# Attention phase: re-cut of the probability-times-value products over the steps, new order of work in the sample step, and full unrolling of the head loop

A Trainium2 kernel in raw Bass, reviewed for correctness before it was run.

## The reference

~~~python
import math
import jax, jax.numpy as jnp
from jax import lax
import numpy as np
D_MODEL = 1024
BATCH = 1
SEQ = 2048
DEPTH = 2
DEC_BATCH = 1
DEC_SEQ = 256
PAST_LEN = 128
N_MIXERS = 2
N_ATTN_LAYERS = (DEPTH + 1) // 2
N_FNET_LAYERS = DEPTH // 2
DA_HEADS = 8
DA_HEAD_DIM = D_MODEL // DA_HEADS // 2
DA_V_DIM = 2 * DA_HEAD_DIM
FN_GROUPS = 8
FN_GROUP_DIM = D_MODEL // FN_GROUPS
Q_BLOCK = 128
EPS = 1e-6
SUBLN_EPS = 1e-5
LAMBDA_STD = 0.1
kernel_name = "diffattn_fnet_interleaved_encoder"
def lambda_init_fn(layer_idx):
    return 0.8 - 0.6 * math.exp(-0.3 * layer_idx)
def rmsnorm(x, g, eps=EPS):
    xf = x.astype(jnp.float32)
    xf = xf * lax.rsqrt(jnp.mean(xf * xf, axis=-1, keepdims=True) + eps)
    return (xf * g.astype(jnp.float32)).astype(x.dtype)
def alibi_slopes(n_heads):
    return 2.0 ** (-(8.0 / n_heads) * jnp.arange(1, n_heads + 1, dtype=jnp.float32))
def diff_attn_branch(h, w_in, w_out, lq1, lk1, lq2, lk2, subln_g, lam_init):
    B, S, D = h.shape
    H, d = DA_HEADS, DA_HEAD_DIM
    proj = h @ w_in
    q, k, v, z = jnp.split(proj, 4, axis=-1)
    q = q.reshape(B, S, H, 2, d).transpose(0, 2, 3, 1, 4)
    k = k.reshape(B, S, H, 2, d).transpose(0, 2, 3, 1, 4)
    v = v.reshape(B, S, H, DA_V_DIM).transpose(0, 2, 1, 3)
    f32 = jnp.float32
    lam = (jnp.exp(jnp.sum(lq1.astype(f32) * lk1.astype(f32)))
           - jnp.exp(jnp.sum(lq2.astype(f32) * lk2.astype(f32))) + lam_init)
    slopes = alibi_slopes(H)
    kpos = jnp.arange(S, dtype=f32)
    scale = d ** -0.5
    def block(start):
        qb = lax.dynamic_slice_in_dim(q, start, Q_BLOCK, axis=3)
        s = jnp.einsum('bhmqd,bhmkd->bhmqk', qb, k,
                       preferred_element_type=f32) * scale
        qpos = start.astype(f32) + jnp.arange(Q_BLOCK, dtype=f32)
        dist = jnp.abs(qpos[:, None] - kpos[None, :])
        s = s - (slopes[:, None, None] * dist)[None, :, None]
        p = jax.nn.softmax(s, axis=-1)
        pd = p[:, :, 0] - lam * p[:, :, 1]
        return jnp.einsum('bhqk,bhkv->bhqv', pd.astype(v.dtype), v)
    starts = jnp.arange(S // Q_BLOCK, dtype=jnp.int32) * Q_BLOCK
    o = lax.map(block, starts)
    o = o.transpose(1, 0, 3, 2, 4).reshape(B, S, H, DA_V_DIM)
    o = rmsnorm(o, subln_g, SUBLN_EPS) * (1.0 - lam_init)
    o = o.reshape(B, S, D) * jax.nn.silu(z)
    return o @ w_out
def fourier_branch(h, w_in, w_out):
    B, S, D = h.shape
    u, z = jnp.split(h @ w_in, 2, axis=-1)
    ug = u.astype(jnp.float32).reshape(B, S, FN_GROUPS, FN_GROUP_DIM)
    f = jnp.fft.fft2(ug, axes=(1, 3), norm="ortho").real
    f = f.reshape(B, S, D).astype(h.dtype)
    return (f * jax.nn.silu(z)) @ w_out
def trunk(x, attn_norm, attn_w_in, attn_lambda_q1, attn_lambda_k1, attn_lambda_q2,
          attn_lambda_k2, attn_subln, attn_w_out, fnet_norm, fnet_w_in, fnet_w_out, final_norm):
    for i in range(DEPTH):
        j = i // N_MIXERS
        if i % N_MIXERS == 0:
            h = rmsnorm(x, attn_norm[j])
            x = x + diff_attn_branch(h, attn_w_in[j], attn_w_out[j], attn_lambda_q1[j],
                                     attn_lambda_k1[j], attn_lambda_q2[j], attn_lambda_k2[j],
                                     attn_subln[j], lambda_init_fn(i))
        else:
            h = rmsnorm(x, fnet_norm[j])
            x = x + fourier_branch(h, fnet_w_in[j], fnet_w_out[j])
    return rmsnorm(x, final_norm)
def setup_inputs(seed: int = 0) -> dict:
    key = jax.random.key(seed)
    ks = jax.random.split(key, 16)
    D = D_MODEL
    na, nf = N_ATTN_LAYERS, N_FNET_LAYERS
    nrm = jax.random.normal
    return {
        "x_prompt": nrm(ks[0], (BATCH, SEQ, D), jnp.float32),
        "x_sample": nrm(ks[1], (DEC_BATCH, DEC_SEQ, D), jnp.float32),
        "attn_norm": 1.0 + 0.01 * nrm(ks[2], (na, D), jnp.float32),
        "attn_w_in": nrm(ks[3], (na, D, 4 * D), jnp.float32) * D ** -0.5,
        "attn_lambda_q1": LAMBDA_STD * nrm(ks[4], (na, DA_HEAD_DIM), jnp.float32),
        "attn_lambda_k1": LAMBDA_STD * nrm(ks[5], (na, DA_HEAD_DIM), jnp.float32),
        "attn_lambda_q2": LAMBDA_STD * nrm(ks[6], (na, DA_HEAD_DIM), jnp.float32),
        "attn_lambda_k2": LAMBDA_STD * nrm(ks[7], (na, DA_HEAD_DIM), jnp.float32),
        "attn_subln": 1.0 + 0.01 * nrm(ks[8], (na, DA_V_DIM), jnp.float32),
        "attn_w_out": nrm(ks[9], (na, D, D), jnp.float32) * D ** -0.5,
        "fnet_norm": 1.0 + 0.01 * nrm(ks[10], (nf, D), jnp.float32),
        "fnet_w_in": nrm(ks[11], (nf, D, 2 * D), jnp.float32) * D ** -0.5,
        "fnet_w_out": nrm(ks[12], (nf, D, D), jnp.float32) * D ** -0.5,
        "final_norm": 1.0 + 0.01 * nrm(ks[13], (D,), jnp.float32),
    }
def reference(x_prompt, x_sample, attn_norm, attn_w_in, attn_lambda_q1, attn_lambda_k1,
              attn_lambda_q2, attn_lambda_k2, attn_subln, attn_w_out, fnet_norm, fnet_w_in,
              fnet_w_out, final_norm):
    y_prompt = trunk(x_prompt, attn_norm, attn_w_in, attn_lambda_q1, attn_lambda_k1,
                     attn_lambda_q2, attn_lambda_k2, attn_subln, attn_w_out, fnet_norm,
                     fnet_w_in, fnet_w_out, final_norm)
    y_sample = trunk(x_sample, attn_norm, attn_w_in, attn_lambda_q1, attn_lambda_k1,
                     attn_lambda_q2, attn_lambda_k2, attn_subln, attn_w_out, fnet_norm,
                     fnet_w_in, fnet_w_out, final_norm)
    return (y_prompt, y_sample)
_drawn_inputs = setup_inputs
def setup_inputs(seed=0):
    import zlib
    import numpy as np
    out = dict(_drawn_inputs(seed))
    spreads = {}
    factors = {'attn_norm': 5.878,
     'attn_lambda_k1': 3.78,
     'attn_lambda_q2': 3.988,
     'attn_subln': 8.0,
     'fnet_norm': 8.0,
     'final_norm': 5.483}
    for name, (base, spread) in spreads.items():
        noise = np.random.default_rng([zlib.crc32(name.encode()), seed]).standard_normal(out[name].shape)
        drawn = base * np.exp(spread * noise) if base else spread * noise
        out[name] = __import__('jax').numpy.asarray(drawn.astype(out[name].dtype))
    for name, factor in factors.items():
        out[name] = (out[name] * factor).astype(out[name].dtype)
    return out
~~~

## The kernel before

This version passed the check below.

Parts that the change does not touch are left out, as marked.

~~~python
import math
from contextlib import ExitStack
import numpy as np
import concourse.bass as bass
from concourse import mybir
F32 = mybir.dt.float32
F32R = mybir.dt.float32r
ALU = mybir.AluOpType
ACT = mybir.ActivationFunctionType
AX_X = mybir.AxisListType.X
P = 128
D = 1024
KB = D // P
S_PROMPT, S_SAMPLE = 2048, 256
T = S_PROMPT + S_SAMPLE
HEADS = 8
HD = 64
GROUP = 512
GROUPS = [(t, min(GROUP, T - t)) for t in range(0, T, GROUP)]
NG = len(GROUPS)
NT = T // P
EPS = 1e-6
SUBLN_EPS = 1e-5
LAM_INIT = 0.8 - 0.6 * math.exp(-0.3 * 0)
SCALE = HD ** -0.5
ALIBI = 32
def wait(eng, sem, value):
    if not (isinstance(value, int) and value <= 0):
        eng.wait_ge(sem, value)
def hold(eng, held, sem, value):
    eng.wait_ge(sem, value)
    eng.sem_inc(held, 1)
def f32(ap):
    return ap.bitcast(F32)
class Memory:
# ... lines 36 to 40 left out
    def sb(self, name, shape, dt=F32):
        return self.stack.enter_context(self.nc.sbuf_tensor(f"{self.tag}_{name}", shape, dt))
    def ps(self, name, shape, dt=F32):
        return self.stack.enter_context(self.nc.psum_tensor(f"{self.tag}_{name}", shape, dt))
    def sem(self, name):
        self.sems.append(self.nc.alloc_semaphore(f"{self.tag}_{name}"))
# ... lines 47 to 50 left out
ARENA = 29696
KIB = 1024
class Arena:
    def __init__(self, nc, stack):
        self.nc = nc
        self.base = (nc.sbuf_base + 31) // 32 * 32
        self.fence = stack.enter_context(nc.sbuf_tensor("arena", [P, ARENA // 4], F32))
# ... lines 58 to 66 left out
def attend_ahead(b, qk_hi, qk_lo, consts):
    S, PAIR = S_PROMPT, 2 * P
# ... lines 69 to 125 left out
COLS = 3 * P
T_PAIR = 2 * COLS
SPANS = T // T_PAIR
W_PAIRS = 2 * HEADS
QUADS = SPANS * W_PAIRS
HALF_K = KB // 2
def project_quads(nc, tag, w_dram, norm_dram, sections, x_cols, copies, arena, ahead):
    SETS = 7
    RING = 10
    BANKS = 6
    FUSED = 8
    SUMMED = (0, 2, 4, 5, 6)
    TILES = ("c21", "c12", "c11", "c22")
    SPLITS = sum(n for n, kind, _ in sections if kind == "split") // 2
    with ExitStack() as stack:
# ... lines 141 to 220 left out
        READY = (0, 1, 2, 3, 0)
# ... lines 222 to 227 left out
        NEEDS = (2, 4, 6, 8, 6, 6, 8)
# ... lines 229 to 233 left out
        LAST = SETS * QUADS
        DONE = (1, 4, 7, 8)
        def wait_tile(eng, n, k):
            if n < W_PAIRS:
                eng.wait_ge(scaled, 4 * n + k + 1)
            else:
                eng.wait_ge(fused, FUSED * n + DONE[k])
        with nc.Block() as block:
            @block.sync
            def _(sp):
# ... lines 244 to 300 left out
            def _(pool):
                def weight_sum(s):
                    n, i = divmod(s, SETS)
                    if n >= QUADS or i not in SUMMED:
                        return
                    pool.wait_ge(raw_in[n % 2], 16 * (n // 2 + 1))
# ... lines 307 to 618 left out
def attend(nc, qk_hi, qk_lo, v_dram, o_dram, consts, lam_vectors, copies, first, rows, subln, ahead, ahead_branch, ahead_gate):
    S, NB = S_PROMPT, S_PROMPT // P
    PAIR = 2 * P
    NP = NB // 2
    NC = NB // 4
    HALF = 2 * GROUP
    RING = 3
    STEPS = NB + 1
    SAMPLE = NB
    SHORT, T0 = S_SAMPLE, S_PROMPT
    SCORES = 4 * NB + 2
    OUTS = NP + 1
    assert SCORES % RING == 0
    with ExitStack() as stack:
        m = Memory(nc, stack, "pa")
# ... lines 634 to 639 left out
        vt = m.sb("vt", [P, T])
        vv = m.sb("vv", [P, NB + 2, P])
        p0 = m.sb("p0", [P, 4, S])
        p1 = m.sb("p1", [P, 2, S])
        wt = m.sb("wt", [P, 2, NB, PAIR])
        o_out = m.sb("o_out", [P, 2, PAIR])
        half_max = m.sb("half_max", [P, 2, 2, 2])
# ... lines 647 to 674 left out
        squared, summed, rooted = m.sem("squared"), m.sem("summed"), m.sem("rooted")
        inverted, normalised, gated = m.sem("inverted"), m.sem("normalised"), m.sem("gated")
        k_in = [[m.sem(f"k_in{s}{n}") for n in range(2)] for s in range(2)]
        q_in = [m.sem(f"q_in{n}") for n in range(2)]
        sample_in = m.sem("sample_in")
        v_in = m.sem("v_in")
        scores = m.sem("scores")
        halves_max = m.sem("halves_max")
        maxima = m.sem("maxima")
        exps = m.sem("exps")
        row_sums = m.sem("row_sums")
        inverses = m.sem("inverses")
        p1_scaled = m.sem("p1_scaled")
        weights, weights_rest = m.sem("weights"), m.sem("weights_rest")
        p1_rest, p0_rest, pool_rest = m.sem("p1_rest"), m.sem("p0_rest"), m.sem("pool_rest")
        turns = m.sem("turns")
        turned_out = m.sem("turned_out")
        pair_done = m.sem("pair_done")
        o_copied = m.sem("o_copied")
        o_stored = [m.sem(f"o_stored{n}") for n in range(2)]
        short_stored = m.sem("short_stored")
        copied = m.sem("copied")
        pool_held, sp_held = m.sem("pool_held"), m.sem("sp_held")
        lam = load_lambda(m, m.sem("lam_in"))
        order = []
        for t in range(STEPS):
            order += [(t, "w", c) for c in range(1 if t == 1 else NC)]
            order += [(t, "v", t - 1)] if 1 <= t <= NC + 1 else []
        UNITS = len(order)
        place = {x: n for n, x in enumerate(order)}
        SKIPPED = NC + 1
        def unit(h, t, kind, c):
            return UNITS * h + place[(t, kind, c)] - SKIPPED
        def turned_block(t):
            return (t - 2) % STEPS
        QUARTERS = {4: (2, 2, 2, 1), 5: (2, 2, 2, 1), 6: (2, 2, 2, 2), 7: (2, 2, 2, 1), 8: (3, 2, 2, 1), 9: (2, 2, 2, 1),
                    10: (2, 2, 2, 2), 11: (2, 2, 2, 2), 12: (2, 2, 2, 2), 13: (2, 2, 2, 2), 14: (2, 2, 2, 2), 15: (2, 2, 2, 1),
                    16: (3, 2, 3, 3), 0: (2, 2, 2, 2), 1: (2, 2, 2, 2), 2: (2, 2, 1, 1), 3: (2, 2, 1, 1)}
        BLOCKS = {q: sum(sizes) for q, sizes in QUARTERS.items()}
        stream = [(g, k) for g in range(NP) for k in range(NB)] + [(NP, 0), (NP, 1)]
        products_of, out_of, copied_at, begun = {}, {}, {}, 0
        for q, n in BLOCKS.items():
            taken = [(g, k, 1 if q < 4 else 0) for g, k in stream[begun:begun + n]]
            begun += n
            sizes = QUARTERS[q]
            assert sum(sizes) == n
            products_of[q] = [taken[sum(sizes[:x]):sum(sizes[:x + 1])] for x in range(4)]
            for x, part in enumerate(products_of[q]):
                for g, k, back in part:
                    if k == (1 if g == NP else NB - 1):
                        assert (g, k, back) == part[-1] and x != 2
                        copied_at[(q, x) if x < 3 else (q + 1, None)] = g, back
                        out_of.setdefault((q + 1) % STEPS, []).append((g, 1 if (q + 1) % STEPS <= 4 else 0))
        assert begun == len(stream)
        def last_turn(g, c):
            turn = ((2 * g + 3) % STEPS, "w", c)
            return max(turn, (1 + c, "v", c), key=lambda x: place[x]) if g == 0 else turn
        def is_first(h):
            return isinstance(h, int) and h == 0
        def is_past(h):
            return isinstance(h, int) and h == HEADS
        def is_last(h):
            return isinstance(h, int) and h == HEADS - 1
        def step_parts(h, q):
            first, scored = is_first(h), not is_past(h)
            return dict(score=scored,
                        before=not (first and q == 0) and (scored or q < 1),
                        weights=not (first and q < 2) and (scored or q < 2),
                        pairs=not (first and q < 4) and (scored or q < 4),
                        out=q in out_of and not (first and q < 6) and (scored or q < 5))
        def run(eng, step):
            for q in range(STEPS):
                step(0, 0, q)
            with eng.Fori(0, HEADS // 2 - 1) as j:
                for s in range(2):
                    for q in range(STEPS):
                        step(2 * j + 1 + s, 1 - s, q)
            for q in range(STEPS):
                step(HEADS - 1, 1, q)
            for q in range(5):
                step(HEADS, 0, q)
        with nc.Block() as block:
            @block.sync
            def _(sp):
                def row(src, h, at, rows, t0, n):
                    return src[bass.ds(h, 1), at:at + rows, t0:t0 + n].rearrange("a p t -> p (a t)")
                def maps(src, h, t0, n):
                    return src[bass.ds(h, 1), :, t0:t0 + n].rearrange("a (n p) t -> p (a n) t", p=HD)
                def load_k(h, hs, n):
                    sp.dma_start(f32(ka[hs][0:HD, n]), row(qk_hi, HEADS + h, HD * n, HD, 0, S)).then_inc(k_in[hs][n], 16)
                    sp.dma_start(f32(ka[hs][HD:P, n]), row(qk_hi, HEADS + h, HD * n, HD, 0, S)).then_inc(k_in[hs][n], 16)
                    sp.dma_start(f32(kb[hs][n][0:HD]), row(qk_lo, HEADS + h, HD * n, HD, 0, S)).then_inc(k_in[hs][n], 16)
                def load_q(h, g):
                    s, t0 = g % 2, g * PAIR
                    sp.dma_start(f32(qa[s][0:HD]), maps(qk_hi, h, t0, PAIR)).then_inc(q_in[s], 16)
                    sp.dma_start(f32(qa[s][HD:P]), maps(qk_lo, h, t0, PAIR)).then_inc(q_in[s], 16)
                    sp.dma_start(f32(qb[s][0:HD]), maps(qk_hi, h, t0, PAIR)).then_inc(q_in[s], 16)
                    for n in range(2):
                        sp.dma_start(f32(qb[s][HD:, n]), row(consts["penalty"], h, 0, ALIBI, t0, PAIR)).then_inc(q_in[s], 16)
                    sp.dma_start(f32(diag[s][:]), row(consts["diag"], h, 0, P, 0, P)).then_inc(q_in[s], 16)
                def load_sample(h):
                    for dst, src, head in ((ka_s[0:HD], qk_hi, HEADS + h), (ka_s[HD:], qk_hi, HEADS + h),
                                           (kb_s[0:HD], qk_lo, HEADS + h), (qa_s[0:HD], qk_hi, h),
                                           (qa_s[HD:], qk_lo, h), (qb_s[0:HD], qk_hi, h)):
                        sp.dma_start(f32(dst), maps(src, head, T0, SHORT)).then_inc(sample_in, 16)
                    for n in range(2):
                        sp.dma_start(f32(qb_s[HD:, n]), row(consts["penalty"], h, 0, ALIBI, 0, SHORT)).then_inc(sample_in, 16)
                    sp.dma_start(f32(diag_s[:]), row(consts["diag"], h, 0, P, 0, P)).then_inc(sample_in, 16)
                def load_v(h):
                    sp.dma_start(vt[:], row(v_dram, h, 0, P, 0, T)).then_inc(v_in, 16)
                sp.dma_start(f32(kb[0][1][0:HD]), row(qk_lo, HEADS, HD, HD, 0, S)).then_inc(k_in[0][1], 16)
                sp.dma_start(f32(kb[0][1][HD:]), consts["position"]).then_inc(k_in[0][1], 16)
                load_q(0, 1)
                sp.dma_start(ident[:], consts["ident"]).then_inc(consts_in, 16)
                load_v(0)
                for n in range(2):
                    sp.dma_start(f32(kb[1][n][HD:]), consts["position"]).then_inc(consts_in, 16)
                    sp.dma_start(f32(kb_s[HD:, n]), consts["position"][:, 0:SHORT]).then_inc(consts_in, 16)
                def step(h, hs, q):
                    parts = step_parts(h, q)
                    follows = not (isinstance(h, int) and h >= HEADS - 1)
                    if parts["score"] and q % 2 == 0 and q < NB and (q + 2 < NB or follows) and not (is_first(h) and q == 0):
                        hold(sp, sp_held, scores, SCORES * h + 4 * q)
                        nxt = q // 2 + 1
                        load_q(h, nxt) if nxt < NP else load_q(h + 1, 0)
                    for g, back in out_of[q] if parts["out"] else ():
                        hold(sp, sp_held, o_copied, OUTS * (h - back) + g + 1)
                        if g < NP:
                            sp.dma_start(row(o_dram, h - back, 0, P, g * PAIR, PAIR), o_out[:, g % 2]).then_inc(o_stored[g % 2], 16)
                        else:
                            sp.dma_start(row(o_dram, h - back, 0, P, T0, SHORT), o_out_s[:]).then_inc(short_stored, 16)
                    if follows and q in (2, 3):
                        if not is_first(h):
                            hold(sp, sp_held, scores, SCORES * h)
                        load_k(h + 1, 1 - hs, q - 2)
                    if follows and q == 6:
                        hold(sp, sp_held, turns, unit(h, NC + 1, "v", NC) + 1)
                        load_v(h + 1)
                    if parts["score"] and q == 7:
# ... lines 814 to 819 left out
                    if is_last(h) and q == 9:
                        sp.wait_ge(scores, SCORES * (HEADS - 1))
                        sp.wait_ge(o_stored[0], 16 * (NP // 2 * (HEADS - 1) + 1))
                        for dst, src in ahead_branch:
                            sp.dma_start(dst, src).then_inc(unit_in, 16)
                        sp.dma_start(row_w[:], subln).then_inc(unit_in, 16)
                        for dst, src in ahead:
                            sp.dma_start(dst, src).then_inc(ahead_in, 16)
                    if is_last(h) and q == NB - 1:
                        sp.wait_ge(scores, SCORES * (HEADS - 1) + 4 * (NB - 2))
                        sp.dma_start(ahead_gate[0], ahead_gate[1]).then_inc(gate_in, 16)
                run(sp, step)
                for s in range(2):
                    sp.wait_ge(o_stored[s], 16 * HEADS * NP // 2)
                sp.wait_ge(short_stored, 16 * HEADS)
                sp.wait_ge(copied, 16 * len(copies))
                sp.wait_ge(ahead_in, 16 * len(ahead))
            @block.tensor
            def _(pe):
                def score_half(h, hs, q, j):
# ... lines 840 to 842 left out
                    if j == 0 and q % 2 == 0:
                        wait(pe, q_in[s], 96 * (NP // 2 * h + q // 4 + s))
                    if q == 0 and half == 0:
                        done = (1 - hs) * (48, 16)[n]
# ... lines 847 to 859 left out
                def score_sample(h, n):
                    no = 4 * NB + n
                    if n == 0:
                        pe.wait_ge(sample_in, 144 * (h + 1))
# ... lines 864 to 871 left out
                def turn_weights(h, t, c):
                    b = turned_block(t)
                    if c == 0:
                        pe.wait_ge(weights, STEPS * h + t - 1)
                    if c == 2:
                        pe.wait_ge(weights_rest, NB * h + t - 1 if t >= 2 else NB * h)
                    wait(pe, turned_out, unit(h, t, "w", c))
                    for x in range(4):
                        if b == SAMPLE:
                            k, qb_no = divmod(x, 2)
                            src = p_s[:, 0, qb_no, k * P:(k + 1) * P]
# ... lines 883 to 886 left out
                def turn_v(h, t, c):
                    if c == 0:
                        pe.wait_ge(v_in, 16 * (h + 1))
                    wait(pe, turned_out, unit(h, t, "v", c))
                    for x in range(4 if c < NC else 2):
                        k = 4 * c + x
                        mm = pe.transpose(turned[:, x * P:(x + 1) * P], vt[:, k * P:(k + 1) * P], ident[:])
                    mm.then_inc(turns, 1)
                def pair_product(h, q, quarter):
                    for g, k, back in products_of[q][quarter]:
                        acc = o_acc[:]
                        if k == 0:
                            wait(pe, o_copied, OUTS * (h - back) + g)
                        if g == NP:
                            if k == 0:
                                pe.wait_ge(turned_out, unit(h, 1, "w", 0) + 1)
                            mm = pe.matmul(acc, vv[:, NB + k], wt_s[:, k], start=k == 0, stop=k == 1)
                        else:
                            if k % 4 == 0:
                                t, kind, c = last_turn(g, k // 4)
                                late = back and 2 * g + 3 < STEPS
                                pe.wait_ge(turned_out, unit(h, t, kind, c) + 1 - (UNITS if late else 0))
                            mm = pe.matmul(acc, vv[:, k], wt[:, g % 2, k], start=k == 0, stop=k == NB - 1)
                        if k == (1 if g == NP else NB - 1):
                            mm.then_inc(pair_done, 1)
                def sum_squares(n):
                    pe.wait_ge(squared, n + 1)
                    for c in range(2):
                        mm = pe.matmul(score[:, n, c], ones[:], sq[:, n, c], start=True, stop=True)
                    mm.then_inc(summed, 1)
                def step(h, hs, q):
                    parts = step_parts(h, q)
                    if is_first(h) and q == 1:
                        pe.wait_ge(consts_in, 80)
                    def half(j):
                        if parts["score"] and q < NB:
                            score_half(h, hs, q, j)
                        elif parts["score"] and j < 2:
                            score_sample(h, j)
                    def turn(c):
                        if parts["weights"] and (q, "w", c) in place:
                            turn_weights(h, q, c)
                    def pair(quarter):
                        if parts["pairs"]:
                            pair_product(h, q, quarter)
                    def turn_value(c):
                        if parts["score"] and (q, "v", c) in place:
                            turn_v(h, q, c)
                    if is_past(h) and q == 0:
                        pe.wait_ge(exps, SCORES * HEADS - 1)
                        sum_squares(1)
                    half(0)
                    half(1)
                    turn(0)
                    pair(0)
                    turn(1)
                    half(2)
                    pair(1)
                    turn(2)
                    half(3)
                    turn(3)
                    pair(2)
                    turn_value(q - 1)
                    pair(3)
                    if is_last(h) and q == SAMPLE:
                        pe.wait_ge(tail_set, 2)
                        pe.wait_ge(exps, SCORES * h + 4 * NB)
                        sum_squares(0)
                run(pe, step)
            @block.scalar
            def _(act):
                lambda_exps(act, lam)
                def take_weights(h, t, c):
                    act.wait_ge(turns, unit(h, t, "w", c) + 1)
                    b = turned_block(t)
                    if b == SAMPLE:
                        act.activation(wt_s[:], turned[:].rearrange("p (k t) -> p k t", k=2), ACT.Copy).then_inc(turned_out, 1)
                        return
                    s, at = (b // 2) % 2, (b % 2) * P
                    act.activation(wt[:, s, 4 * c:4 * c + 4, at:at + P], turned[:].rearrange("p (k t) -> p k t", k=4),
                                   ACT.Copy).then_inc(turned_out, 1)
                def take_v(h, t, c):
                    act.wait_ge(turns, unit(h, t, "v", c) + 1)
                    n = 4 if c < NC else 2
                    act.activation(vv[:, 4 * c:4 * c + n], turned[:, :n * P].rearrange("p (k t) -> p k t", k=n),
                                   ACT.Copy).then_inc(turned_out, 1)
                def exponential(h, q, j):
                    n, half = divmod(j, 2)
                    act.wait_ge(maxima, 2 * (STEPS * h + q) + n + 1)
                    if j == 0 and not (is_first(h) and q < 4):
                        last = unit(h, q - 2, "w", NC - 1) if q >= 4 else unit(h, 0, "w", NC - 1) if q == 3 else \
                            unit(h, NB - 2 + q, "w", NC - 1) - UNITS
                        act.wait_ge(turns, last + 1)
                    if j == 2 and not (is_first(h) and q < 2):
                        act.wait_ge(weights, STEPS * h + q - (1 if q >= 2 else 2))
                    if j == 3 and not (is_first(h) and q < 2):
                        act.wait_ge(weights_rest, NB * h + (q - 1 if q >= 1 else -1))
                    dst = p0[:, q % 4] if n == 0 else p1[:, q % 2]
                    act.activation(dst[:, half * HALF:(half + 1) * HALF],
# ... lines 986 to 988 left out
                def exponential_sample(h, n):
                    act.wait_ge(maxima, 2 * (STEPS * h + SAMPLE) + n + 1)
                    if n == 0 and not is_first(h):
                        act.wait_ge(turns, unit(h, 1, "w", 0) + 1)
                        act.wait_ge(weights, STEPS * h)
                    for b in range(2):
                        e = act.activation(p_s[:, n, b], score[:, (4 * NB + n) % RING, 0, b * SHORT:(b + 1) * SHORT], ACT.Exp,
                                           bias=neg_s[:, n, b:b + 1], scale=SCALE, accum_out=sum_s[:, n, b:b + 1])
                    e.then_inc(exps, 1)
                def step(h, hs, q):
                    parts = step_parts(h, q)
                    def take(c):
                        if parts["weights"] and (q, "w", c) in place:
                            take_weights(h, q, c)
                    def exp(j):
                        if parts["score"] and q < NB:
                            exponential(h, q, j)
                        elif parts["score"] and j < 2:
                            exponential_sample(h, j)
                    def copy_out(x):
                        if (q, x) not in copied_at:
                            return
                        g, back = copied_at[(q, x)]
                        if is_first(h) and back or is_past(h) and not back:
                            return
                        act.wait_ge(pair_done, OUTS * (h - back) + g + 1)
                        if g < NP:
                            wait(act, o_stored[g % 2], 16 * (NP // 2 * (h - back) + g // 2))
                            act.activation(o_out[:, g % 2], o_acc[:], ACT.Copy).then_inc(o_copied, 1)
                        else:
                            wait(act, short_stored, 16 * (h - back))
                            act.activation(o_out_s[:], o_acc[:], ACT.Copy).then_inc(o_copied, 1)
                    copy_out(None)
                    def unit_root(n):
                        act.wait_ge(tail_set, 2)
                        act.wait_ge(summed, n + 1)
                        act.activation(whole(sq[:, n]), whole(score[:, n]), ACT.Sqrt, bias=eps[:, 0:1],
                                       scale=1.0 / P).then_inc(rooted, 1)
                    take(0)
                    if is_past(h) and q == 0:
                        unit_root(0)
                    copy_out(0)
                    take(1)
                    if is_past(h) and q == 0:
                        unit_root(1)
                    exp(0)
                    copy_out(1)
                    take(2)
                    exp(1)
                    take(3)
                    exp(2)
                    if parts["score"] and (q, "v", q - 1) in place:
                        take_v(h, q, q - 1)
                    exp(3)
                run(act, step)
            @block.vector
            def _(dve):
                lambda_dots(dve, lam)
                lambda_negative(dve, lam)
                def maximum(h, q, j):
                    n, half = divmod(j, 2)
                    dve.wait_ge(scores, SCORES * h + 4 * q + j + 1)
                    dve.tensor_reduce(half_max[:, q % 2, n, half:half + 1],
                                      score[:, (4 * q + j) % RING].rearrange("p a b -> p (a b)"),
                                      AX_X, ALU.max).then_inc(halves_max, 1)
                def negative(h, q, n):
                    dve.wait_ge(halves_max, SCORES * h + 4 * q + 2 * n + 2)
                    dve.tensor_scalar(neg_max[:, q % 2, n:n + 1], half_max[:, q % 2, n, 0:1],
                                      half_max[:, q % 2, n, 1:2], -SCALE, ALU.max, ALU.mult).then_inc(maxima, 1)
                def maximum_sample(h, n):
                    dve.wait_ge(scores, SCORES * h + 4 * NB + n + 1)
                    dve.tensor_reduce(max_s[:, n], score[:, (4 * NB + n) % RING, 0].rearrange("p (b t) -> p b t", b=2),
                                      AX_X, ALU.max).then_inc(halves_max, 1)
                    dve.wait_ge(halves_max, SCORES * h + 4 * NB + n + 1)
                    dve.tensor_scalar(neg_s[:, n], max_s[:, n], -SCALE, None, ALU.mult).then_inc(maxima, 1)
                def inverse_sums(h, q):
                    if q == 0:
# ... lines 1066 to 1070 left out
                    dve.tensor_tensor(row_sum[:, par], half_sum[:, par, :, 0], half_sum[:, par, :, 1],
                                      ALU.add).then_inc(row_sums, 1)
                    dve.wait_ge(row_sums, NB * h + q)
                    dve.reciprocal(inv_sum[:, par], row_sum[:, par]).then_inc(inverses, 1)
                def combine(h, q):
                    dve.wait_ge(p1_scaled, STEPS * h + q)
                    if q == 0:
                        for b in range(2):
# ... lines 1079 to 1083 left out
                    dve.scalar_tensor_tensor(out=a, in0=a, scalar=inv_sum[:, par, 0:1], in1=p1[:, par, :HALF],
                                             op0=ALU.mult, op1=ALU.add).then_inc(weights, 1)
                def step(h, hs, q):
                    parts = step_parts(h, q)
                    if q == SAMPLE:
                        maximum_sample(h, 0)
                        inverse_sums(h, q)
# ... lines 1091 to 1105 left out
                dve.memset(eps[:], SUBLN_EPS).then_inc(tail_set, 1)
                run(dve, step)
                dve.wait_ge(unit_in, 48)
                dve.tensor_scalar(row_w[:], row_w[:], 1.0 - LAM_INIT, None, ALU.mult).then_inc(row_set, 1)
# ... lines 1110 to 1119 left out
            def _(pool):
                lambda_load(pool, lam, lam_vectors)
                pool.wait_ge(lam["done"], 2)
                pool.wait_ge(tail_set, 1)
                def step(h, hs, q):
                    if not step_parts(h, q)["before"]:
                        return
                    hold(pool, pool_held, inverses, STEPS * h + q)
                    if q == 0:
                        for b in range(2):
# ... lines 1130 to 1139 left out
                    pool.tensor_scalar(b, b, inv_sum[:, par, 0:1], ones[:, 0:1], ALU.mult, ALU.mult).then_inc(p0_rest, 1)
                    hold(pool, pool_rest, p1_rest, NB * h + q)
                    hold(pool, pool_rest, p0_rest, NB * h + q)
                    pool.tensor_tensor(b, b, p1[:, par, HALF:], ALU.add).then_inc(weights_rest, 1)
                    if is_last(h) and q == 13:
                        pool.wait_ge(unit_in, 48)
                        for n in range(2):
                            unit_n = whole(rows["b_in"][:, n])
                            pool.tensor_tensor(whole(sq[:, n]), unit_n, unit_n, ALU.mult).then_inc(squared, 1)
                run(pool, step)
                pool.wait_ge(gate_in, 16)
                pool.wait_ge(normalised, 1)
                pool.tensor_tensor(whole(rows["g_in"][:]), whole(rows["b_in"][:, 0]), whole(rows["g_in"][:]), ALU.mult).then_inc(gated, 1)
PAIR_T = 2 * P
N_PAIRS = T // PAIR_T
def project_rows(nc, tag, w_dram, branch, gate, residual, out, ident_dram=None, subln=None, columns=None, column_norm=None, final_norm=None, first=None, branches=1, ahead=(), columns_last=None, branch_last=None):
    HALF_H = KB // 2
    N_UNITS = 2 * N_PAIRS
    SLOTS = 4
    rms = subln is not None
    NORMED = 2 if rms else 0
    with ExitStack() as stack:
# ... lines 1162 to 1219 left out
        SPLIT = 6
# ... lines 1221 to 1230 left out
        def part(buffer, n):
            u = n % 2
            return buffer[:, (n // 2) % 2, HALF_H * u:HALF_H * u + HALF_H]
        with nc.Block() as block:
            @block.sync
            def _(sp):
# ... lines 1237 to 1344 left out
            def _(pe):
# ... lines 1346 to 1365 left out
                def first_pair(u):
                    pe.wait_ge(a_lo, u + 1)
                    for k in range(HALF_H * u, HALF_H * u + HALF_H):
# ... lines 1369 to 1372 left out
                        if rms and k % 2 == 1:
                            sum_squares(k // 2 + 2)
                def turn(t):
                    pe.wait_ge(rows_done, t + 1)
                    wait(pe, turns_taken, t)
# ... lines 1378 to 1387 left out
                if columns is not None:
                    turn(0)
                for p in range(2, N_PAIRS + 1):
                    t = 2 * p - 2
# ... lines 1392 to 1399 left out
                    if columns is not None:
                        turn(t - 1)
                    pe.wait_ge(added, 2 * (t - 1) + 1)
                    multiply(t + 1, 0)
# ... lines 1404 to 1407 left out
                    if columns is not None:
                        turn(t)
                if columns is not None:
                    turn(NT - 1)
            @block.scalar
            def _(act):
# ... lines 1414 to 1599 left out
GATE_T = 3 * P
N_GATE = T // GATE_T
def project_gate(nc, tag, w_dram, h_dram, dest, first, ahead, h_last):
    RAW, STAGES = 3, 4
    with ExitStack() as stack:
# ... lines 1605 to 1622 left out
        HALF_K = KB // 2
        def halves(buffer, g, u):
            return buffer[:, g % 2, HALF_K * u:HALF_K * u + HALF_K]
        def halves_in(g, u):
            return h_in[g % 2][:, HALF_K * u:HALF_K * u + HALF_K]
        with nc.Block() as block:
            @block.sync
            def _(sp):
# ... lines 1631 to 1727 left out
def fourier_constants():
    c = np.arange(P)
    turn = 2 * np.pi * np.outer(c, c) / P
    out = {}
    halves = [np.cos(turn)[:, :HD + 1], np.sin(turn)[:, :HD], np.zeros((P, 1))]
    out["chan"] = np.concatenate(halves, 1).astype(np.float32)
    S, H = S_PROMPT, S_PROMPT // 4
# ... lines 1735 to 1749 left out
    S = S_SAMPLE
    t = np.arange(S)
    turn = 2 * np.pi * np.outer(t, t) / S
    out["short"] = np.stack(round12(np.stack([np.cos(turn), -np.sin(turn)]) / math.sqrt(S * P)))
    return {k: np.ascontiguousarray(v) for k, v in out.items()}
PAIRS = HEADS // 2
COS_HALF = 2 * P + PAIRS
COS = 2 * COS_HALF
SIN = HEADS * HD
def fourier_layer(nc, h_dram, w_dram, f_dram, consts, first, rows, ahead, ahead_gate, ahead_branch, f_last):
    S, H, TB = S_PROMPT, S_PROMPT // 4, S_PROMPT // 4 // P
    RING = 3
    N_PREP = HEADS
    with ExitStack() as stack:
        m = Memory(nc, stack, "fl")
        wc = m.sb("wc", [P, 2, KB, COS], F32R)
# ... lines 1766 to 1826 left out
        def banks(unit):
            slot = unit_no[unit] % RING
            return ps[:, 2 * slot:2 * slot + 2]
        def wait_banks(eng, unit):
            n = unit_no[unit]
            if n < RING:
                eng.wait_ge(w_lo, 3 * N_PREP)
                return
            before = units[n - RING]
            if before[0] in ("short", "tile", "middle"):
                eng.wait_ge(out_lo, rows_units.index(before) + 1)
            elif before[0] == "nyquist":
                eng.wait_ge(nyq_copied, 4)
            elif before[0] == "even":
                eng.wait_ge(x_copied, before[1] + 1)
            else:
                eng.wait_ge(f_done, 4 * before[1] + 4)
        def wait_ring(eng, user):
            n = ring_no[user]
            if n < RING:
                return
            before = ring_users[n - RING]
            if before[0] == "short":
                eng.wait_ge(products, unit_no[("short", "sin", before[1])] + 1)
            else:
                eng.wait_ge(products, unit_no[before] + 1)
        def ring_tile(user, part):
            return ring[ring_no[user] % RING][:, part]
# ... lines 1855 to 1859 left out
        for n, (phase, j) in enumerate(fold_order):
# ... lines 1861 to 1863 left out
            mixed_by.append(mixes)
        with nc.Block() as block:
            @block.sync
            def _(sp):
# ... lines 1868 to 2183 left out
            def _(dve):
# ... lines 2185 to 2219 left out
                def fold_tiles(n):
# ... lines 2221 to 2228 left out
                    if n:
                        dve.wait_ge(tile_lo, 2 * n + 2)
                    if cos or j:
                        dve.tensor_tensor(second, near, far, ALU.subtract if cos else ALU.add).then_inc(folded, 1)
                    else:
# ... lines 2234 to 2332 left out
def encoder(nc, x_prompt, x_sample, x_cols, attn_norm, attn_w_in, lq1, lk1, lq2, lk2, attn_subln, attn_w_out,
            fnet_norm, fnet_w_u, fnet_w_gate, fnet_w_out, final_norm, const_in, y_prompt, y_sample):
    def scratch(name, shape):
        return nc.dram_tensor(name, shape, F32, kind="Internal").ap()
# ... lines 2337 to 2344 left out
    with ExitStack() as stack:
        arena = Arena(nc, stack)
        pa, oa, fg, fl, of = attend_first(arena), rows_first(arena, "oa"), gate_first(arena), fourier_first(arena), rows_first(arena, "of")
        columns_last, rows_last = nc.alloc_semaphore("columns_last"), nc.alloc_semaphore("rows_last")
# ... lines 2349 to 2364 left out
def kernel(**inputs):
    import concourse.bacc as bacc
    from concourse.bass_utils import run_bass_kernel_spmd
    nc = bacc.Bacc("TRN2", target_bir_lowering=False, num_devices=1)
    arrays = {}
    def feed(name, a):
        a = np.ascontiguousarray(a)
        arrays[name] = a
        return nc.dram_tensor(name, a.shape, mybir.dt.from_np(a.dtype), kind="ExternalInput").ap()
# ... lines 2374 to 2383 left out
    outs = {n: nc.dram_tensor(n, s, F32, kind="ExternalOutput").ap()
# ... lines 2385 to 2395 left out
~~~

## The change

The change evens out the 130 value products that run beside the score steps, eight in most steps and eleven in the sample step. In the sample step the tensor engine now finishes an output pair before the transposes, and the scalar engine evacuates it first. The table of evacuations allows the sample output to be copied at the start of the following step, with the step index wrapped and the head offset set to match. The head loop is written out in Python rather than run as a hardware loop, so each head has constant wait values.

~~~diff
--- before.py
+++ after.py
@@ -706,11 +706,10 @@
         def unit(h, t, kind, c):
             return UNITS * h + place[(t, kind, c)] - SKIPPED
         def turned_block(t):
             return (t - 2) % STEPS
-        QUARTERS = {4: (2, 2, 2, 1), 5: (2, 2, 2, 1), 6: (2, 2, 2, 2), 7: (2, 2, 2, 1), 8: (3, 2, 2, 1), 9: (2, 2, 2, 1),
-                    10: (2, 2, 2, 2), 11: (2, 2, 2, 2), 12: (2, 2, 2, 2), 13: (2, 2, 2, 2), 14: (2, 2, 2, 2), 15: (2, 2, 2, 1),
-                    16: (3, 2, 3, 3), 0: (2, 2, 2, 2), 1: (2, 2, 2, 2), 2: (2, 2, 1, 1), 3: (2, 2, 1, 1)}
+        QUARTERS = {4: (2, 2, 1, 1), **{q: (2, 2, 2, 2) for q in range(5, NB - 1)}, NB - 1: (2, 2, 2, 1),
+                    NB: (3, 3, 3, 2), 0: (2, 2, 2, 2), 1: (2, 2, 2, 2), 2: (2, 2, 1, 1), 3: (2, 2, 0, 0)}
         BLOCKS = {q: sum(sizes) for q, sizes in QUARTERS.items()}
         stream = [(g, k) for g in range(NP) for k in range(NB)] + [(NP, 0), (NP, 1)]
         products_of, out_of, copied_at, begun = {}, {}, {}, 0
         for q, n in BLOCKS.items():
@@ -721,10 +720,10 @@
             products_of[q] = [taken[sum(sizes[:x]):sum(sizes[:x + 1])] for x in range(4)]
             for x, part in enumerate(products_of[q]):
                 for g, k, back in part:
                     if k == (1 if g == NP else NB - 1):
-                        assert (g, k, back) == part[-1] and x != 2
-                        copied_at[(q, x) if x < 3 else (q + 1, None)] = g, back
+                        assert (g, k, back) == part[-1] and (x != 2 or g == NP)
+                        copied_at[(q, x) if x < 3 and g < NP else ((q + 1) % STEPS, None)] = g, 1 if (q + 1) % STEPS <= 4 else 0
                         out_of.setdefault((q + 1) % STEPS, []).append((g, 1 if (q + 1) % STEPS <= 4 else 0))
         assert begun == len(stream)
         def last_turn(g, c):
             turn = ((2 * g + 3) % STEPS, "w", c)
@@ -742,16 +741,11 @@
                         weights=not (first and q < 2) and (scored or q < 2),
                         pairs=not (first and q < 4) and (scored or q < 4),
                         out=q in out_of and not (first and q < 6) and (scored or q < 5))
         def run(eng, step):
-            for q in range(STEPS):
-                step(0, 0, q)
-            with eng.Fori(0, HEADS // 2 - 1) as j:
-                for s in range(2):
-                    for q in range(STEPS):
-                        step(2 * j + 1 + s, 1 - s, q)
-            for q in range(STEPS):
-                step(HEADS - 1, 1, q)
+            for h in range(HEADS):
+                for q in range(STEPS):
+                    step(h, h % 2, q)
             for q in range(5):
                 step(HEADS, 0, q)
         with nc.Block() as block:
             @block.sync
@@ -934,21 +928,30 @@
                             turn_v(h, q, c)
                     if is_past(h) and q == 0:
                         pe.wait_ge(exps, SCORES * HEADS - 1)
                         sum_squares(1)
-                    half(0)
-                    half(1)
-                    turn(0)
-                    pair(0)
-                    turn(1)
-                    half(2)
-                    pair(1)
-                    turn(2)
-                    half(3)
-                    turn(3)
-                    pair(2)
-                    turn_value(q - 1)
-                    pair(3)
+                    if q == SAMPLE:
+                        half(0)
+                        pair(0)
+                        half(1)
+                        for c in range(NC):
+                            turn(c)
+                            if c < NC - 1:
+                                pair(c + 1)
+                    else:
+                        half(0)
+                        half(1)
+                        turn(0)
+                        pair(0)
+                        turn(1)
+                        half(2)
+                        pair(1)
+                        turn(2)
+                        half(3)
+                        turn(3)
+                        pair(2)
+                        turn_value(q - 1)
+                        pair(3)
                     if is_last(h) and q == SAMPLE:
                         pe.wait_ge(tail_set, 2)
                         pe.wait_ge(exps, SCORES * h + 4 * NB)
                         sum_squares(0)
@@ -1023,12 +1026,15 @@
                         act.wait_ge(tail_set, 2)
                         act.wait_ge(summed, n + 1)
                         act.activation(whole(sq[:, n]), whole(score[:, n]), ACT.Sqrt, bias=eps[:, 0:1],
                                        scale=1.0 / P).then_inc(rooted, 1)
+                    if q == SAMPLE:
+                        copy_out(0)
                     take(0)
                     if is_past(h) and q == 0:
                         unit_root(0)
-                    copy_out(0)
+                    if q != SAMPLE:
+                        copy_out(0)
                     take(1)
                     if is_past(h) and q == 0:
                         unit_root(1)
                     exp(0)
~~~

## The check

The check is the build for the chip, then a run in the instruction-level simulator with its race detector on. The run must end, and the outputs must be finite and agree with the reference within bounds. The ways it can end:

A. it passes
B. a data race: two accesses to the same memory (SBUF, PSUM or DRAM) that nothing orders, a PSUM bank conflict among them
C. a semaphore race: a wait that different increments can meet, or an increment or clear that is not ordered with a wait and can change what the wait sees
D. deadlock or hang: instructions wait on each other for ever, whether the build finds the cycle, the simulator stops, or the run times out
E. NaN or inf turns up in an output or on the way
F. wrong values: finite, but they differ from the reference by more than the check allows
G. a read of memory that was never written or still holds another tile's data, or an access out of bounds
H. the build refuses the kernel: no space, an operand or instruction that the hardware rules do not allow, or a check of the builder such as low-precision accumulation
I. the chip stops the program with an error

## The review, before the run

Constants: `NB` 16, `STEPS` 17, `NP` 8, `OUTS` 9, `UNITS` 70, `SKIPPED` 5.

**Totals.** The new `QUARTERS` sum to 6 + 80 + 7 + 11 + 8 + 8 + 6 + 4 = 130, which is the length of `stream`, so `assert begun == len(stream)` holds. Pairs end in these quarters:
- g0 to g4 end in quarter 0 of steps 6, 8, 10, 12 and 14.
- g5 (index 95) ends in quarter 0 of step 16, whose range is 93 to 103.
- g6 (111) ends in quarter 3 of step 0.
- g7 (127) ends in quarter 0 of step 3, and g8 (129) in quarter 1 of step 3.

None of these trips the `x != 2 or g == NP` assertion.

**Turned weights before use.** g needs `(2g+3, "w", c)`. g0 starts at step 4, g1 at 6, and so on to g6 at 16, g7 at 1 and g8 at 3. Each starts after the turn it needs. For g0, the "v" units for c = 2 and 3 come at steps 3 and 4, and they are read at step 5. Safe.

**Reuse of `wt`.** g2 overwrites slot 0 from step 6. By then only k14 and k15 of g0 remain, and they run in `pair(0)` before `turn(3)`. `take_weights` for c = 3 waits on that turn. The same holds for g1 to g4. At step 16, `pair(0)` now precedes every turn. Safe.

**Score ring in step 16.** `half(0)` and `half(1)` come from `score_sample`. The probabilities they depend on are exponentials of step 15, which ACT reaches without needing step 16. Safe.

**Unrolling.** `h % 2` gives the same `hs` as the old `1 - s`. `is_first`, `is_last` and `is_past` see integers as intended. Safe.

**Evacuation of `o_acc`.** This is the least trustworthy place. PE writes it, ACT reads it, and `pair_done` and `o_copied` order the two. The table entry was `g, back`, with `back` belonging to the step of the product. It is now `g, 1 if (q + 1) % STEPS <= 4 else 0`. That offset is right for the key `((q + 1) % STEPS, None)`, because the copy then runs in the next step. It is also right for SP's `out_of`. It is applied as well to the key `(q, x)`, where the copy runs in step q itself.

The two differ when q = 16: (16 + 1) % 17 = 0, so back = 1, although step 16 still belongs to head h. g5 now ends exactly there with x = 0, so `copied_at[(16, 0)] = (5, 1)`. `products_of` still carries back = 0 for that step.

Trace head 0, step 16:
- ACT calls `copy_out(0)` first. `if is_first(h) and back ...: return` fires, so g5 is not copied. `o_copied` stays at 5, from g0 to g4.
- ACT runs `take(0)` and then `take(1)`, which waits for the turn `(16, "w", 1)`.
- PE runs `half(0)`, `pair(0)`, `half(1)`, `turn(0)` and then `pair(1)`. That quarter is indices 96 to 98 and begins with g6, k0, so `wait(pe, o_copied, OUTS * (h - back) + g)` asks for 6.
- `turn(1)` stands behind `pair(1)` in PE's order.

PE waits for a sixth copy that ACT has skipped, and ACT waits for a turn behind that wait. No other engine increments `o_copied`. SP then also stalls at head 1, step 0, on `o_copied` ≥ 6.

For later heads the same entry would make ACT wait on `pair_done` of the previous head, which is already met. It would then read `o_acc` without order against the running product. The run does not get that far.

The other entries are right: (1, None) has g6 with back 1, (3, 0) has g7 with back 1, and (4, None) has g8 with back 1. Entries at steps 6 to 14 have back 0.

Numerics do not change. No allocation changes, so space is not in question.

A 1%, B 3%, C 1%, D 93%, E 0%, F 1%, G 0%, H 1%, I 0%.

Forecast: D

## The result

The version deadlocked.

~~~text
DeadlockException: Deadlock detected!
simulate(): machine quiescent with 29 timeline(s) still parked — deadlock:
  core 0 I-11625: parked on SemWait { wait: SyncWait { sync_type: semaphore, id: 137, ant_name: Some("pa_o_copied"), wait_mode: sem_ge_imm, wait_value: Some(6), wait_reg: None }, receive_overhead_ns: 0 }
  core 0 I-13266: parked on SemWait { wait: SyncWait { sync_type: semaphore, id: 137, ant_name: Some("pa_o_copied"), wait_mode: sem_ge_imm, wait_value: Some(6), wait_reg: None }, receive_overhead_ns: 12 }
  core 0 I-20191: parked on SemWait { wait: SyncWait { sync_type: semaphore, id: 134, ant_name: Some("pa_turns"), wait_mode: sem_ge_imm, wait_value: Some(63), wait_reg: None }, receive_overhead_ns: 8 }
  core 0 I-20193: parked on DeviceAcquire { device: Engine { engine: Activation, component: WAIT_STAGE }, role: OTHER, parts: DeviceParts { mask: 65535, mode: 0 } }
  core 0 I-20194: parked on DeviceAcquire { device: Engine { engine: Activation, component: WAIT_STAGE }, role: OTHER, parts: DeviceParts { mask: 65535, mode: 0 } }
  core 0 I-20196: parked on DeviceAcquire { device: Engine { engine: Activation, component: WAIT_STAGE }, role: OTHER, parts: DeviceParts { mask: 65535, mode: 0 } }
  core 0 I-20198: parked on DeviceAcquire { device: Engine { engine: Activation, component: WAIT_STAGE }, role: OTHER, parts: DeviceParts { mask: 65535, mode: 0 } }
  core 0 I-20199: parked on DeviceAcquire { device: Engine { engine: Activation, component: WAIT_STAGE }, role: OTHER, parts: DeviceParts { mask: 65535, mode: 0 } }
  core 0 I-20201: parked on DeviceAcquire { device: Engine { engine: Activation, component: WAIT_STAGE }, role: OTHER, parts: DeviceParts { mask: 65535, mode: 0 } }
  core 0 I-20203: parked on DeviceAcquire { device: Engine { engine: Activation, component: WAIT_STAGE }, role: OTHER, parts: DeviceParts { mask: 65535, mode: 0 } }
  core 0 I-20205: parked on DeviceAcquire { device: Engine { engine: Activation, component: ISSUE_QUEUE }, role: OTHER, parts: DeviceParts { mask: 65535, mode: 0 } }
  core 0 I-22992: parked on SemWait { wait: SyncWait { sync_type: semaphore, id: 122, ant_name: Some("pa_scores"), wait_mode: sem_ge_imm, wait_value: Some(67), wait_reg: None }, receive_overhead_ns: 7 }
  core 0 I-22994: parked on DeviceAcquire { device: Engine { engine: DVE, component: WAIT_STAGE }, role: OTHER, parts: DeviceParts { mask: 65535, mode: 0 } }
  core 0 I-22996: parked on DeviceAcquire { device: Engine { engine: DVE, component: WAIT_STAGE }, role: OTHER, parts: DeviceParts { mask: 65535, mode: 0 } }
[cut]
~~~

## The repair

A later version passed the same check. Against the failing version:

~~~diff
--- before.py
+++ after.py
@@ -716,20 +716,24 @@
             taken = [(g, k, 1 if q < 4 else 0) for g, k in stream[begun:begun + n]]
             begun += n
             sizes = QUARTERS[q]
             assert sum(sizes) == n
             products_of[q] = [taken[sum(sizes[:x]):sum(sizes[:x + 1])] for x in range(4)]
             for x, part in enumerate(products_of[q]):
                 for g, k, back in part:
                     if k == (1 if g == NP else NB - 1):
                         assert (g, k, back) == part[-1] and (x != 2 or g == NP)
-                        copied_at[(q, x) if x < 3 and g < NP else ((q + 1) % STEPS, None)] = g, 1 if (q + 1) % STEPS <= 4 else 0
-                        out_of.setdefault((q + 1) % STEPS, []).append((g, 1 if (q + 1) % STEPS <= 4 else 0))
+                        after = (q + 1) % STEPS
+                        if x < 2 and g < NP:
+                            copied_at[(q, x)] = g, back
+                        else:
+                            copied_at[(after, None)] = g, 1 if after <= 4 else 0
+                        out_of.setdefault(after, []).append((g, 1 if after <= 4 else 0))
         assert begun == len(stream)
         def last_turn(g, c):
             turn = ((2 * g + 3) % STEPS, "w", c)
             return max(turn, (1 + c, "v", c), key=lambda x: place[x]) if g == 0 else turn
         def is_first(h):
             return isinstance(h, int) and h == 0
         def is_past(h):
             return isinstance(h, int) and h == HEADS
         def is_last(h):
~~~

## Why

The fault is the value stored under the key for a copy made within the same step:

`copied_at[(q, x) if x < 3 and g < NP else ((q + 1) % STEPS, None)] = g, 1 if (q + 1) % STEPS <= 4 else 0`

One line fills two kinds of key. Under `((q + 1) % STEPS, None)` ACT copies in the next step, so a head offset worked out from the next step is right. Under `(q, x)` ACT copies in step q, and the right offset is the product's own `back`, which is `1 if q < 4 else 0`. The two offsets differ only at q = 16, where (16 + 1) % 17 = 0 gives 1 while step 16 still belongs to head h.

The new `QUARTERS` give steps 4 to 15 a total of 6 + 80 + 7 = 93 products, so quarter 0 of step 16 holds products 93 to 95. Product 95 ends pair g = 5, so `copied_at[(16, 0)]` becomes (5, 1).

Head 0, step 16, in code order:

1. ACT calls `copy_out(0)`, now ahead of `take(0)`. `if is_first(h) and back or is_past(h) and not back:` is true, so it returns. Only g0 to g4 have been copied, and `o_copied` is 5.
2. PE runs `half(0)`, `pair(0)`, `half(1)` and `turn(0)`. ACT's `take(0)` is served.
3. PE enters `pair(1)`. Product 96 is g = 6, k = 0, and `wait(pe, o_copied, OUTS * (h - back) + g)` asks for 6.
4. ACT is in `take(1)`. The place of (16, "w", 1) is 67, so it waits for 67 - 5 + 1 = 63 on `turns`. The holder, `turn(1)`, stands after `pair(1)` in PE's program.

PE needs the copy that ACT passed over, and ACT needs a turn behind PE's wait.

The message fits. `pa_turns` at 63 is `take(1)`. `pa_o_copied` at 6 appears twice: PE's wait, and SP's `hold(sp, sp_held, o_copied, OUTS * (h - back) + g + 1)` at head 1, step 0, for g = 5. `pa_scores` at 67 is DVE's first maximum of head 1 (66 + 1), which shows that both sample scores of head 0 were made. The Activation and DVE instructions parked on `WAIT_STAGE` or `ISSUE_QUEUE` are queued work.

The line of the repair that removes the fault is `copied_at[(q, x)] = g, back`. The entry becomes (5, 0). ACT waits for `pair_done` ≥ 6, which PE gives at the end of `pair(0)`, copies g5 and raises `o_copied` to 6. This is a cure: the copy is made, after the product it reads.

The rest of the repair changes nothing. The assertion already excludes x = 2 for g < NP, so `x < 2` and `x < 3` select the same entries. `after` only names `(q + 1) % STEPS`. The `out_of` offset is as before, because SP stores one step later.

The unrolled loop, the new `QUARTERS` and both reorderings for `SAMPLE` remain in the version that passed, so they are not the fault. Pair g5 ended in step 16 under the old table too (quarter 1, with offset 0).

The lines of I-11625 and I-13266 name no engine. Later heads under the wrong entry were not run.

## On a chip

The chip would hang as well: the code has PE and ACT wait on increments that each holds back from the other. The Trainium skill, "Debugging Trainium Hangs", lists an unsatisfiable set of semaphore waits among the causes of a kernel hang; no chip run is shown.

## The review in hindsight

The review named the cause and the letter. The deciding step was to ask in which step each key of `copied_at` is used: "It is applied as well to the key `(q, x)`, where the copy runs in step q itself." It then looked for the q at which the two offsets differ, found 16, and showed from the sums of `QUARTERS` that g5 ends there.

It did not stop at the wrong entry. It put PE's order in step 16 beside ACT's and found the wait for 6 ahead of `turn(1)`. It also predicted SP's stall at head 1, step 0. The message shows `pa_o_copied` at 6 twice, as traced, and `pa_turns` at 63, the count for the turn `(16, "w", 1)` that the review named without giving its number.

What it says of later heads, a copy not ordered with the running product, was not run. The review itself says that the run does not get that far.

## What to carry to other kernels

When one expression fills a table for two kinds of key, check the value separately for each: here an offset right for "copied in the next step" was wrong for "copied in this step". Evaluate a wrapped index such as `(q + 1) % STEPS` at the last step, where it crosses into the next head. A guard that skips an entry also skips its increment, so count the increments that remain against the next wait. Then write the two engines' orders side by side to see whether that wait stands in front of what the other engine needs.
